# A change to a kernel

A Trainium2 kernel in raw Bass. Each change is traced through the code before it is run; then its result is given, and at the end why.

## The inputs

From the reference program:

~~~python
D_MODEL = 1024
BATCH = 1
SEQ = 1024
DEPTH = 1
D_MIX = D_MODEL
D_REC = D_MIX // 2
N_REC_BLOCKS = 8
REC_BLOCK = D_REC // N_REC_BLOCKS
CONV_WIDTH = 4
RGLRU_C = 8.0
D_ATT = D_MIX - D_REC
HEAD_DIM = 64
N_HEADS = D_ATT // HEAD_DIM
Q_BLOCK = 128
D_IN_PROJ = 2 * D_REC + 3 * D_ATT + N_HEADS
N_EXPERTS = 32
TOP_K = 4
D_EXPERT = D_MODEL
SWIGLU_LIMIT = 7.0
SWIGLU_ALPHA = 1.702
EXPERT_BLOCK = 128
EPS = 1e-6
kernel_name = "hybrid_rglru_fox_moe_layer"
_drawn_inputs = setup_inputs
def setup_inputs(seed: int = 0) -> dict:
    key = jax.random.key(seed)
    ks = jax.random.split(key, 24)
    f32 = jnp.float32
    L = DEPTH
    def nrm(k, shape, scale):
        return jax.random.normal(k, shape, f32) * scale
    a0 = jax.random.uniform(ks[9], (L, D_REC), f32, 0.9, 0.999)
    sig = a0 ** (1.0 / RGLRU_C)
    rg_lambda = jnp.log(sig) - jnp.log1p(-sig)
    return {
        "x": nrm(ks[0], (BATCH, SEQ, D_MODEL), 1.0),
        "ln1_w": 1.0 + nrm(ks[1], (L, D_MODEL), 0.02),
        "w_in": nrm(ks[2], (L, D_MODEL, D_IN_PROJ), D_MODEL ** -0.5),
        "conv_w": nrm(ks[3], (L, CONV_WIDTH, D_REC), CONV_WIDTH ** -0.5),
        "conv_b": nrm(ks[4], (L, D_REC), 0.02),
        "w_rg_a": nrm(ks[5], (L, N_REC_BLOCKS, REC_BLOCK, REC_BLOCK), REC_BLOCK ** -0.5),
        "b_rg_a": nrm(ks[6], (L, D_REC), 0.02),
        "w_rg_i": nrm(ks[7], (L, N_REC_BLOCKS, REC_BLOCK, REC_BLOCK), REC_BLOCK ** -0.5),
        "b_rg_i": nrm(ks[8], (L, D_REC), 0.02),
        "rg_lambda": rg_lambda,
        "b_forget": jax.random.uniform(ks[10], (L, N_HEADS), f32, 1.0, 4.0),
        "q_norm_w": 1.0 + nrm(ks[11], (L, HEAD_DIM), 0.02),
        "k_norm_w": 1.0 + nrm(ks[12], (L, HEAD_DIM), 0.02),
        "rec_out_norm_w": 1.0 + nrm(ks[13], (L, D_REC), 0.02),
        "attn_out_norm_w": 1.0 + nrm(ks[14], (L, D_ATT), 0.02),
        "w_out": nrm(ks[15], (L, D_MIX, D_MODEL), D_MIX ** -0.5),
        "ln2_w": 1.0 + nrm(ks[16], (L, D_MODEL), 0.02),
        "w_router": nrm(ks[17], (L, D_MODEL, N_EXPERTS), D_MODEL ** -0.5),
        "b_router": nrm(ks[18], (L, N_EXPERTS), 0.01),
        "w_gate_up": nrm(ks[19], (L, N_EXPERTS, D_MODEL, 2 * D_EXPERT), D_MODEL ** -0.5),
        "b_gate_up": nrm(ks[20], (L, N_EXPERTS, 2 * D_EXPERT), 0.02),
        "w_down": nrm(ks[21], (L, N_EXPERTS, D_EXPERT, D_MODEL), D_EXPERT ** -0.5),
        "b_down": nrm(ks[22], (L, N_EXPERTS, D_MODEL), 0.02),
    }
def setup_inputs(seed=0):
    import zlib
    import numpy as np
    out = dict(_drawn_inputs(seed))
    spreads = {}
    factors = {'b_rg_a': 4.714,
     'b_rg_i': 4.983,
     'q_norm_w': 2.759,
     'k_norm_w': 2.759,
     'b_gate_up': 6.825,
     'b_down': 7.832}
    for name, (base, spread) in spreads.items():
        noise = np.random.default_rng([zlib.crc32(name.encode()), seed]).standard_normal(out[name].shape)
        drawn = base * np.exp(spread * noise) if base else spread * noise
        out[name] = __import__('jax').numpy.asarray(drawn.astype(out[name].dtype))
    for name, factor in factors.items():
        out[name] = (out[name] * factor).astype(out[name].dtype)
    return out
~~~

## The kernel

This version passes the check below. Parts that the changes do not touch are left out, as marked.

~~~python
from contextlib import ExitStack
import concourse.bass as bass
from concourse import mybir
P = 128
D = 1024
S = 1024
T = S // P
KT = D // P
DR = 512
CT = DR // P
H, HD = 8, 64
TAPS = 4
E_, TOPK = 32, 4
CHUNK = 256
NB = CHUNK // P
# ... lines 16 to 20 left out
ITEMS = E_ + TOPK * S // CHUNK
# ... lines 22 to 27 left out
AX = mybir.AxisListType
# ... lines 29 to 33 left out
        self.eng, self.sem, self.n = eng, sem, 0
# ... lines 35 to 38 left out
def stage_a(nc, m, a):
    with ExitStack() as ctx:
        def at(name, shape, dt, off):
            return nc.alloc_sbuf_tensor_at("A_" + name, shape, dt, offset=m.base + off)
        def sem(name):
            m.done_sems.append(nc.alloc_semaphore(name="A_" + name))
            return m.done_sems[-1]
        def psum(name, shape):
            return ctx.enter_context(nc.psum_tensor("A_" + name, shape, F32))
# ... lines 48 to 52 left out
        w_hi = [at(f"w_hi{i}", [P, KT, P], F32R, o + 4 * KIB * (3 + i)) for i in range(2)]
# ... lines 54 to 131 left out
        block = ctx.enter_context(nc.Block())
# ... lines 133 to 192 left out
        def _(act):
            step = Chain(act, act_step)
            def split_hi(n):
                act.wait_ge(w_in_s[n % 3], 16 * (n // 3 + 1))
                if n < 16:
                    if n >= 2:
                        act.wait_ge(proj_s, n - 1)
                    act.activation(w_hi[n % 2][:], w_st[n % 3][:], ACT.Copy).then_inc(whi_s, 1)
# ... lines 201 to 234 left out
            def recur(c):
# ... lines 236 to 240 left out
                for b in range(2):
                    r, o_ = slice(b * HD, (b + 1) * HD), (b + 1) % 2 * HD
# ... lines 243 to 323 left out
        def _(dve):
            step = Chain(dve, dve_step)
            def split_lo(n):
                dve.wait_ge(whi_s, n + 1)
                hi = w_hi[n % 2][:] if n < 16 else v_hi[:, :, (n - 16) * P:(n - 15) * P]
                lo = w_lo[n % 2][:] if n < 16 else v_lo[:, :, (n - 16) * P:(n - 15) * P]
                dve.tensor_tensor(lo, w_st[n % 3][:], f32(hi), ALU.subtract).then_inc(wlo_s, 1)
# ... lines 331 to 352 left out
            def h_part(g):
                half, k = g // KT, g % KT
                dve.wait_ge(h_hi_s, g + 1)
                dve.scalar_tensor_tensor(out=h_lo[:, k, half * 512:(half + 1) * 512], in0=p_g[g % 2][:, g // 2 % 2, :],
                                         scalar=ln1[:, k:k + 1], in1=f32(h_hi[:, k, half * 512:(half + 1) * 512]),
                                         op0=ALU.mult, op1=ALU.subtract).then_inc(h_lo_s, 1)
# ... lines 359 to 408 left out
            for n in range(16):
# ... lines 410 to 435 left out
                elif n == 10:
                    log1p_exp(T * H, 2)
                    dve.tensor_tensor(m.logf[:], z, zlog, ALU.subtract).then_inc(logf_s, 1)
# ... lines 439 to 466 left out
            dve.tensor_tensor(rs[:], rs[:], rs_b[0:NR, :], ALU.subtract).then_inc(rest_s, 1)
            dve.wait_ge(mid_s, 1)
            dve.tensor_tensor(rs_b[64:64 + NR, :], rs[:], rs_b[32:32 + NR, :], ALU.subtract).then_inc(rest_s, 1)
            dve.wait_ge(c_hi_s, 1)
            dve.tensor_tensor(c_row[:], c_row[:], m.c_b[0:H, :], ALU.subtract).then_inc(c_rest, 1)
            dve.wait_ge(c_mid_s, 1)
            step(dve.tensor_tensor(m.c_b[64:64 + H, :], c_row[:], m.c_b[32:32 + H, :], ALU.subtract))
# ... lines 474 to 476 left out
        def _(pe):
            def three(out, hi, lo, xhi, xlo, first, last):
                pe.matmul(out, hi, xhi, start=first, stop=False)
                pe.matmul(out, hi, xlo, start=False, stop=False)
                return pe.matmul(out, lo, xhi, start=False, stop=last)
# ... lines 482 to 495 left out
            def project(n, half, k):
                r = slice(half * 512, (half + 1) * 512)
                return three(p_in[n % 2][:, half, :], w_hi[n % 2][:, k, :], w_lo[n % 2][:, k, :],
# ... lines 499 to 535 left out
            def gates(c):
# ... lines 537 to 542 left out
                for half in range(2):
                    for g, w in enumerate((wa, wi)):
                        for b in range(2):
                            r, o_ = slice(b * HD, (b + 1) * HD), (b + g) % 2 * HD
# ... lines 547 to 574 left out
            for n in range(2, 16):
                project_all(n)
                if n <= 8 and n % 2 == 0:
                    gates(n // 2 - 1)
# ... lines 579 to 591 left out
            for t in range(T):
                if t >= 4:
                    pe.wait_ge(v_act, t - 3)
                for k in range(KT):
                    r = slice(t * P, (t + 1) * P)
# ... lines 597 to 604 left out
def stage_b(nc, m, a):
    with ExitStack() as ctx:
        def at(name, shape, dt, off):
            return nc.alloc_sbuf_tensor_at("B_" + name, shape, dt, offset=m.base + off)
        def sem(name):
            return ctx.enter_context(nc.semaphore("B_" + name))
# ... lines 611 to 620 left out
        p_s = [ctx.enter_context(nc.psum_tensor(f"B_p_s{i}", [P, S], F32)) for i in range(2)]
        p_t = ctx.enter_context(nc.psum_tensor("B_p_t", [P, S], F32))
        p_o = [ctx.enter_context(nc.psum_tensor(f"B_p_o{i}", [P, DR], F32)) for i in range(2)]
# ... lines 624 to 644 left out
        def rows_of(q, side):
            i = blocks[q][side]
            return slice(i * P, (i + 1) * P)
        def out_at(side):
            return 2 * P * side
        def home_of(n):
            return p_o[1] if n % 4 >= 2 else p_t
# ... lines 652 to 655 left out
        def spread_home(h):
            if h < 2:
                return [p_s[h][:, 0:512], p_s[h][:, 512:S]]
            return [p_t[:, 0:512], p_t[:, 512:S]] if h % 2 == 0 else [p_o[0][:], p_o[1][:]]
        block = ctx.enter_context(nc.Block())
# ... lines 661 to 669 left out
        def _(pe):
# ... lines 671 to 680 left out
            def score_pair(n):
# ... lines 682 to 688 left out
                for c0 in range(0, L, 512):
                    c1 = min(c0 + 512, L)
                    for e in range(2):
                        r = slice(e * HD, (e + 1) * HD)
# ... lines 693 to 828 left out
        def _(dve):
# ... lines 830 to 835 left out
            def subtract(n):
# ... lines 837 to 846 left out
                dve.tensor_tensor_reduce(out=tile_of(n)[:, 0:L], in0=p_s[n % 2][:, 0:L], in1=c_key[:, h, 0:L],
                                         scale=1.0, scalar=-3.0e38, op0=ALU.subtract, op1=ALU.max,
# ... lines 849 to 876 left out
            subtract(0)
            subtract(1)
            key_rows(4)
            subtract(2)
            subtract(3)
# ... lines 882 to 884 left out
            for u in range(NU):
                n = 4 * u
                inverse(n + 2)
                if u + 1 < NU:
                    subtract(n + 4)
                    subtract(n + 5)
# ... lines 891 to 893 left out
                if u + 1 < NU:
                    subtract(n + 6)
                    subtract(n + 7)
# ... lines 897 to 902 left out
                if u % 2 and u // 2 < KT - 2:
                    k = u // 2
                    dve.wait_ge(wo_hi_s, k + 1)
                    dve.tensor_tensor(m.wo_lo[:, k, :], wo_raw[:, k, :], f32(m.wo_hi[:, k, :]),
                                      ALU.subtract).then_inc(wo_lo_s, 1)
# ... lines 908 to 911 left out
def stage_c(nc, m, a):
    with ExitStack() as ctx:
        def at(name, shape, dt, off):
            return nc.alloc_sbuf_tensor_at("C_" + name, shape, dt, offset=m.base + off)
        def sem(name):
            return ctx.enter_context(nc.semaphore("C_" + name))
# ... lines 918 to 931 left out
        p_m = [ctx.enter_context(nc.psum_tensor(f"C_p_m{i}", [P, 512], F32)) for i in range(2)]
        p_o = [ctx.enter_context(nc.psum_tensor(f"C_p_o{i}", [P, D], F32)) for i in range(2)]
        p_l = [ctx.enter_context(nc.psum_tensor(f"C_p_l{i}", [P, E_], F32)) for i in range(2)]
# ... lines 935 to 943 left out
        block = ctx.enter_context(nc.Block())
# ... lines 945 to 969 left out
        def _(pool):
            step = Chain(pool, pool_step)
            pool.wait_ge(mix_lo_s, CT)
            for ap, pattern, base, mult in ((m.iota_e, [[1, E_]], 0, 0), (m.iota_lo, [[1, P], [0, GROUP]], 0, 0),
                                            (m.iota_hi, [[1, NB * (ITEMS + 1)], [0, GROUP]], 0, 0),
                                            (m.row_no, [[P, T], [0, TOPK]], 1, 1),
                                            (m.spare, [[0, ITEMS + 1], [P, NB]], S, 1), (m.item_no, [[0, 1]], 0, 1),
                                            (m.limit, [[-FINE, NV + 1]], WIDTHS[1] + FINE, 0),
                                            (m.fulls, [[CHUNK, S // CHUNK]], CHUNK, 0)):
# ... lines 979 to 984 left out
            step(pool.memset(m.limit[:, 0:1], float(CHUNK)))
# ... lines 986 to 990 left out
        def _(act):
# ... lines 992 to 1000 left out
            for g in range(2 * CT):
                c, half = g % CT, g // CT
                r = slice(half * 512, (half + 1) * 512)
# ... lines 1004 to 1022 left out
        def _(dve):
            step = Chain(dve, dve_step)
            for c in range(CT):
                dve.wait_ge(mix_hi_s, c + 1)
                dve.tensor_tensor(mix_lo[:, c, :], m.rec[:, c, :], f32(mix_hi[:, c, :]), ALU.subtract).then_inc(mix_lo_s, 1)
            for half in range(2):
                r = slice(half * 512, (half + 1) * 512)
# ... lines 1030 to 1033 left out
                if half == 0:
                    for i in range(2):
                        k = KT - 2 + i
                        dve.wait_ge(wo_hi_s, i + 1)
                        dve.tensor_tensor(m.wo_lo[:, k, :], wo_raw[:, k, :], f32(m.wo_hi[:, k, :]),
                                          ALU.subtract).then_inc(wo_lo_s, 1)
                for c in range(CT):
                    dve.wait_ge(mix_hi_s, CT + 4 * half + c + 1)
                    dve.tensor_tensor(mix_lo[:, CT + c, r], m.att[:, c, r], f32(mix_hi[:, CT + c, r]),
                                      ALU.subtract).then_inc(mix_lo_s, 1)
            dve.wait_ge(in_s, 48)
            def logits(t):
# ... lines 1046 to 1048 left out
                q = slice(TOPK * t, TOPK * (t + 1))
# ... lines 1050 to 1054 left out
                step(dve.tensor_reduce(m.chosen_b[:, t, :], m.picked[:, q, :].rearrange("p k e -> p e k"), AX.X, ALU.max))
# ... lines 1056 to 1075 left out
        def _(pe):
            def part(t, ks):
                r = slice(t * P, (t + 1) * P)
                for half in range(2):
                    w = slice(half * 512, (half + 1) * 512)
# ... lines 1081 to 1141 left out
def stage_d(nc, m, a):
    NI = ITEMS + 1
    SLOTB = NB * NI
# ... lines 1145 to 1149 left out
    with ExitStack() as ctx:
# ... lines 1151 to 1163 left out
        def sem(name):
            return ctx.enter_context(nc.semaphore("D_" + name))
        ex, esum = at("ex", [P, T, TOPK], F32), at("esum", [P, T], F32)
        cnt, full, rem = (at(n, [P, E_], F32) for n in ("cnt", "full", "rem"))
        four = at("four", [P, S // CHUNK, E_], F32)
# ... lines 1169 to 1186 left out
        p_pos = ctx.enter_context(nc.psum_tensor("D_p_pos", [P, T, E_], F32))
        p_cnt = ctx.enter_context(nc.psum_tensor("D_p_cnt", [P, E_], F32))
        p_row = ctx.enter_context(nc.psum_tensor("D_p_row", [P, SLOTB], F32))
        p_gate = ctx.enter_context(nc.psum_tensor("D_p_gate", [P, 2, SLOTB], F32))
        p_b = ctx.enter_context(nc.psum_tensor("D_p_b", [P, 32, E_], F32))
        p_eid = ctx.enter_context(nc.psum_tensor("D_p_eid", [P, P], F32))
        p_warm = ctx.enter_context(nc.psum_tensor("D_p_warm", [P, 4 * P], F32))
# ... lines 1194 to 1196 left out
        bias_in, bias_mm, bias_s = sem("bias_in"), sem("bias_mm"), sem("bias_s")
        eid_s, eid_mm, items_s = sem("eid_s"), sem("eid_mm"), sem("items_s")
        rows_in_s, zeroed, idx_s = sem("rows_in_s"), sem("zeroed"), sem("idx_s")
        block = ctx.enter_context(nc.Block())
        @block.sync
        def _(sp):
# ... lines 1203 to 1205 left out
            e = sp.value_load(m.items[0:1, 0:1], min_val=0, max_val=E_ - 1)
# ... lines 1207 to 1209 left out
        def _(pool):
# ... lines 1211 to 1214 left out
            pool.tensor_copy(m.first_idx[:], m.rows_in[:, 0:NB]).then_inc(idx_s, 1)
            pool.wait_ge(idx_s, 1)
            for b in range(NB):
                pool.indirect_dma_start(m.first_rows[:, b, :], None, m.h2_d,
                                        bass.IndirectOffsetOnAxis(ap=m.first_idx[:, b:b + 1], axis=0),
                                        bounds_check=token_max, oob_is_err=False).then_inc(m.gathered, 16)
        @block.scalar
        def _(act):
# ... lines 1223 to 1225 left out
            act.activation(m.bias[:], p_b[:, 0:24, :].rearrange("p j e -> p e j"), ACT.Copy).then_inc(bias_s, 1)
        @block.vector
        def _(dve):
            step = Chain(dve, dve_step)
            dve.tensor_tensor(ex[:], m.top8[:, :, 0:TOPK], m.top8[:, :, 0:1].to_broadcast([P, T, TOPK]),
                              ALU.subtract).then_inc(gap_s, 1)
            dve.wait_ge(pos_mm, 1)
            step(dve.tensor_copy(cnt[:], p_cnt[:]))
            step(dve.tensor_tensor(four[:], cnt[:].unsqueeze(1).to_broadcast([P, S // CHUNK, E_]),
                                   m.fulls[:].unsqueeze(2).to_broadcast([P, S // CHUNK, E_]), ALU.is_ge))
            step(dve.tensor_reduce(full[:], four[:].rearrange("p q e -> p e q"), AX.X, ALU.add))
            step(dve.scalar_tensor_tensor(out=rem[:], in0=full[:], scalar=-float(CHUNK), in1=cnt[:],
# ... lines 1238 to 1240 left out
            step(dve.tensor_tensor(kind[:], over[:, 1:NV + 1, :], over[:, 0:NV, :], ALU.subtract))
# ... lines 1242 to 1248 left out
            step(dve.tensor_reduce(eid[:], over[:, 0:NV, :].rearrange("p v e -> p (v e)"), AX.X, ALU.add))
# ... lines 1250 to 1252 left out
            step(dve.tensor_scalar(full_rows[:], full[:], float(CHUNK), None, ALU.mult))
            step(dve.tensor_tensor(start[:], upto[:], share[:], ALU.subtract))
            step(dve.tensor_scalar(base_full[:], start[:, 0, :], float(CHUNK), None, ALU.mult))
            step(dve.tensor_tensor(start[:, 0, :], start[:, 0, :], full[:], ALU.add))
            step(dve.tensor_tensor(start[:], start[:], kind[:], ALU.mult))
            step(dve.tensor_reduce(jump[:], start[:].rearrange("p v e -> p e v"), AX.X, ALU.add))
            step(dve.scalar_tensor_tensor(out=jump[:], in0=jump[:], scalar=float(CHUNK), in1=base_full[:],
                                          op0=ALU.mult, op1=ALU.subtract))
            step(dve.tensor_tensor(jump[:], jump[:], full_rows[:], ALU.subtract))
# ... lines 1262 to 1271 left out
            step(dve.tensor_reduce(dest[:], slot_of[:], AX.X, ALU.add))
# ... lines 1273 to 1282 left out
            for g in range(0, NG, BATCH):
                at_g = slice(g, g + BATCH)
# ... lines 1285 to 1289 left out
            step(dve.tensor_reduce(esum[:], ex[:], AX.X, ALU.add))
# ... lines 1291 to 1299 left out
            step(dve.tensor_tensor(ex_lo[:], ex_q, ex_hi[:], ALU.subtract))
            for g in range(0, NG, BATCH):
                at_g = slice(g, g + BATCH)
# ... lines 1303 to 1312 left out
            step(dve.scalar_tensor_tensor(out=m.gates[:], in0=p_gate[:, 0, :], scalar=1.0 / UP, in1=low_part[:],
# ... lines 1314 to 1352 left out
def stage_e(nc, m, a, fast):
    SW, SX = (2.0 ** 8, 2.0 ** 4) if fast else (1.0, 2.0 ** 12)
    S1 = SW * SX
# ... lines 1356 to 1358 left out
    tag = "E" if fast else "G"
    NC = 12
    NG = 8
    CW = 256
    RI = 4
    RING = 6
    NP = 4
    FREE = 2
# ... lines 1367 to 1370 left out
    with ExitStack() as ctx:
        def at(name, shape, dt, off):
            return nc.alloc_sbuf_tensor_at(tag + "_" + name, shape, dt, offset=m.base + off)
        def sem(name):
            return ctx.enter_context(nc.semaphore(tag + "_" + name))
        w_st = m.w_st if fast else [at(f"w_st{i}", [P, KT, 2 * CW], F32, 16 * KIB * i) for i in range(NSLOT)]
        o = 16 * NSLOT
        if fast:
            hi_at, lo_at = [o + 4 * i for i in range(RI)] + [180, 184], [o + 4 * (RI + i) for i in range(RI)] + [194, 198]
            w_hi = [at(f"w_hi{i}", [P, KT, CW], F16, hi_at[i] * KIB) for i in range(RING)]
            w_lo = [at(f"w_lo{i}", [P, KT, CW], F16, lo_at[i] * KIB) for i in range(RING)]
        o += 8 * RI
        if fast:
            x_hi, x_lo = (at(n, [P, KT, CHUNK], F16, (o + 4 * i) * KIB) for i, n in enumerate(("x_hi", "x_lo")))
        else:
            x_f = at("x_f", [P, KT, CHUNK], F32, o * KIB)
        o += 8
        a_f = at("a_f", [P, KT, CHUNK], F32, o * KIB)
        if fast:
            a_hi, a_lo = (at(n, [P, KT, CHUNK], F16, (o + 4 * i) * KIB) for i, n in enumerate(("a_hi", "a_lo")))
        rows = at("rows", [P, NB, D], F32, 144 * KIB)
        y_t = at("y_t", [P, KT, CHUNK], F32, 152 * KIB)
        y_rows = at("y_rows", [P, NB, D], F32, 160 * KIB)
        gate, sig, up = ([at(f"{n}{i}", [P, 2, CHUNK], F32, (168 + 4 * q + 2 * i) * KIB) for i in range(2)]
                         for q, n in enumerate(("gate", "sig", "up")))
        bias = at("bias", [P, 24], F32, 202 * KIB)
        gates = at("gates", [P, NB], F32, 202 * KIB + 128)
        idx_in = at("idx_in", [P, NB], U32, 202 * KIB + 192)
        idx_out = at("idx_out", [P, NB], U32, 202 * KIB + 256)
        total, total_all, peak, peak_min = (at(n, [P, NC], F32, 203 * KIB + 64 * i)
                                            for i, n in enumerate(("total", "total_all", "peak", "peak_min")))
        warm = at("warm", [P, 1], F32, 202 * KIB + 704)
        out_of = at("out_of", [P, 4], F32, 202 * KIB + 512)
        ln2 = at("ln2", [P, KT], F32, 202 * KIB + 576)
        ln2_peak = at("ln2_peak", [P, 1], F32, 202 * KIB + 640)
        p_g, p_u, p_d, p_t = ([ctx.enter_context(nc.psum_tensor(f"{tag}_{n}{i}", [P, 2, 256], F32)) for i in range(2)]
                              for n in ("p_g", "p_u", "p_d", "p_t"))
        w_in = m.w_in if fast else [sem(f"w_in{i}") for i in range(NSLOT)]
        hi_s, lo_s, gu_mm, d_mm = sem("hi_s"), sem("lo_s"), sem("gu_mm"), sem("d_mm")
# ... lines 1410 to 1417 stand in the diff
            "peak_s", "fold_s", "ln2_in", "judge_s", "bad_s", "bad_mm"))
        x_out_s = x_lo_s if fast else x_hi_s
        down_hi_s, down_lo_s, down_peak_s, act_s, act_hi_s = (sem(n) for n in (
            "down_hi_s", "down_lo_s", "down_peak_s", "act_s", "act_hi_s"))
        def staged(c):
            return w_st[slot(c)][:, :, part(c) * CW:(part(c) + 1) * CW]
        def blocks(w):
            return -(-w // P)
        def x_step(w):
            return NP // (2 * blocks(w))
        def x_bank(g, first):
            return p_d[g - 2] if first and g >= 2 else p_t[g % 2]
        def halves(w):
            return fast and w >= HALVES
# ... lines 1432 to 1434 left out
        def border(eng, v):
            return eng.value_load(m.bounds[0:1, v:v + 1], min_val=0, max_val=ITEMS - 1)
        def early_borders(eng):
            return [border(eng, v) for v in range(EARLY)] if fast else []
        def by_class(eng, n_items, early, body):
            if not fast:
                with eng.Fori(0, n_items) as i:
                    body(i, CHUNK)
# ... lines 1443 to 1459 left out
        def expert(eng, i):
            return eng.value_load(m.items[0:1, bass.ds(i, 1)], min_val=0, max_val=E_ - 1)
        def count(eng):
            return eng.value_load((m.n_items if fast else m.n_redo)[0:1, 0:1], min_val=1 if fast else 0, max_val=ITEMS - 1)
        def if_any(eng, n_items, body):
            if fast:
                body()
            else:
                with eng.If(n_items > 0):
                    body()
        block = ctx.enter_context(nc.Block())
        @block.sync
        def _(sp):
            def load(e, q):
                sp.dma_start(w_st[q][:], weights_of(a, e, q)).then_inc(w_in[q], 16)
            if fast:
# ... lines 1476 to 1479 left out
            n_items = count(sp)
            def run():
                if fast:
# ... lines 1483 to 1502 left out
                def load_down(i, e_next):
                    sp.wait_ge(down_lo_s, NP * i + 2)
                    load(e_next, 4)
                    sp.wait_ge(down_lo_s, NP * i + 4)
                    load(e_next, 5)
                if fast:
                    n_wide = sp.value_load(m.n_wide[0:1, 0:1], min_val=0, max_val=ITEMS - 1)
# ... lines 1510 to 1516 left out
                    with sp.If(n_items - 1 > n_wide):
                        with sp.Fori(n_wide, n_items - 1) as i:
# ... lines 1519 to 1523 left out
                else:
                    with sp.Fori(0, n_items - 1) as i:
# ... lines 1526 to 1529 left out
                        sp.wait_ge(d_mm, NP * i + 2)
                        load(e_next, 4)
                        sp.wait_ge(d_mm, NP * i + 4)
                        load(e_next, 5)
                once, ahead = sp.snap(16 * n_items), sp.snap(16 * n_items + 16)
                for q in range(NSLOT):
                    sp.wait_ge(w_in[q], ahead if fast and q < 2 else once)
                sp.sem_inc(gone_s, 1)
            if_any(sp, n_items, run)
        @block.gpsimd
        def _(pool):
            def gather(i, k):
                pool.tensor_copy(idx_in[:], m.rows_in[:, bass.ds(i * NB, NB)]).then_inc(idx_s, 1)
                pool.wait_ge(idx_s, k)
                pool.sem_inc(gone_s, 1)
                for b in range(NB):
# ... lines 1546 to 1553 stand in the diff
                                            y_rows[:, b, :], None, bounds_check=token_max, oob_is_err=False,
                                            compute_op=ALU.add).then_inc(scattered, 16)
            n_items = count(pool)
# ... lines 1557 to 1562 stand in the diff
                    pool.sem_inc(cleared, 1)
                    pool.sem_inc(idx_s, 1)
                    pool.sem_inc(gone_s, 1)
                else:
                    pool.memset(rows[:], 0.0).then_inc(cleared, 1)
                    pool.wait_ge(cleared, 1)
                    gather(0, 1)
                pool.iota(idx_out[:], pattern=[[P, NB]], base=S, channel_multiplier=1).then_inc(cleared, 1)
                pool.wait_ge(cleared, 2)
                pool.memset(warm[:], 0.0).then_inc(warm_s, 1)
                pool.wait_ge(warm_s, 1)
                pool.memset(gates[:], 0.0).then_inc(gates_s, 1)
                pool.wait_ge(gates_s, 1)
                pool.memset(y_t[:], 0.0).then_inc(yt_s, FREE)
                pool.wait_ge(yt_s, FREE)
                pool.memset(y_rows[:], 0.0).then_inc(y_rows_s, FREE)
                pool.wait_ge(y_rows_s, FREE)
                pool.sem_inc(gate_s, FREE)
                pool.sem_inc(up_s, FREE)
                pool.wait_ge(x_mm, NP)
                pool.wait_ge(gathered, 16 * NB)
                gather(1, 2)
                def body(i, w):
                    send(i)
                    pool.tensor_copy(gates[:], m.gates[:, bass.ds(i * NB, NB)]).then_inc(gates_s, 1)
                    pool.wait_ge(x_mm, NP * (i + 2))
                    pool.wait_ge(gathered, 16 * NB * (i + 2))
                    gather(i + 2, 2 * i + 3)
                    pool.wait_ge(scattered, 16 * NB * (i + 1))
# ... lines 1592 to 1602 stand in the diff
                act.activation(w_hi[r][:], staged(c), ACT.Copy, scale=SW).then_inc(hi_s if c < NG else down_hi_s, 1)
            def x_part(i, g, w, first=False):
                act.wait_ge(x_mm, NP * i + x_step(w) * (g + 1))
                k0, b = 4 * (g % 2), g // 2
                n = min(w - b * P, P)
                act.activation((x_hi if fast else x_f)[:, k0:k0 + 4, b * P:b * P + n],
                               x_bank(g, first)[:].rearrange("p a (b n) -> p (a b) n", n=P)[:, :, 0:n], ACT.Copy, scale=SX
                               ).then_inc(x_hi_s, x_step(w))
            def y_part(i, j, nb):
                act.wait_ge(y_mm, NP * i + (j + 2) % NP + 1)
                if j == 0:
                    act.wait_ge(scattered, 16 * NB * (i + 1))
                act.wait_ge(gates_s, i + (2 if j < 2 else 1))
                for b in range(nb):
                    ins = act.activation(y_rows[:, b, j * CW:(j + 1) * CW], p_t[j % 2][:, b, :], ACT.Copy,
                                         scale=gates[:, b:b + 1])
                ins.then_inc(y_rows_s, 1)
            any_items = None if fast else count(act)
            def run():
                if fast:
                    act.wait_ge(w_in[slot(0)], 16)
                    split_hi(0, 0)
                for g in range(NP):
                    x_part(0, g, CHUNK, True)
                if fast:
# ... lines 1628 to 1630 left out
                n_items = count(act)
                early = early_borders(act)
                def body(i, w):
                    def sigmoid(j):
                        act.wait_ge(gate_s, FREE + NP * i + j + 1)
                        act.activation(sig[j % 2][:, :, 0:w], gate[j % 2][:, :, 0:w], ACT.Sigmoid, scale=ALPHA / S1
                                       ).then_inc(sig_s, 1)
                    def y_bias(j):
                        if j == 0:
                            act.wait_ge(bias_s, i + 1)
                        act.wait_ge(d_mm, NP * i + j + 1)
                        if fast and not halves(w) and j % 2 == 1:
                            act.sem_inc(down_lo_s, 2)
# ... lines 1644 to 1648 left out
                    def activated_hi(j):
                        act.wait_ge(act_s, NP * i + j + 1)
# ... lines 1651 to 1657 left out
                    for c in range(NG):
# ... lines 1659 to 1667 left out
                        else:
                            act.wait_ge(gu_mm, NG * i + c + 1)
                            if fast:
# ... lines 1671 to 1673 left out
                        if c < 2:
                            y_part(i, 2 + c, NB)
# ... lines 1676 to 1680 left out
                    for g in range(2, 2 * blocks(w)):
                        x_part(i + 1, g, w)
                    y_bias(0)
                    if halves(w):
                        act.wait_ge(gu_mm, NG * i + NG)
                        next_hi(1)
                    y_bias(1)
                    if halves(w):
                        next_hi(2)
                    y_bias(2)
                    y_part(i, 0, blocks(w))
                    if halves(w):
                        next_hi(3)
# ... lines 1694 to 1707 stand in the diff
                    largest()
                dve.scalar_tensor_tensor(out=w_lo[r][:], in0=staged(c), scalar=SW, in1=w_hi[r][:],
                                         op0=ALU.mult, op1=ALU.subtract,
                                         accum_out=total[:, c:c + 1]).then_inc(lo_s if c < NG else down_lo_s, 1)
                if not first:
                    largest()
            def fold(k, wide):
                dve.wait_ge(fold_s, 2 * k)
                dve.wait_ge(peak_s, NG * k)
                dve.wait_ge(down_peak_s, NP * (k + 1) if wide else NP)
                dve.tensor_tensor(total_all[:], total_all[:], total[:], ALU.add).then_inc(fold_s, 1)
                dve.tensor_tensor(peak_min[:], peak_min[:], peak[:], ALU.min).then_inc(fold_s, 1)
            def x_part(i, g, w, first=False):
# ... lines 1721 to 1732 stand in the diff
                if fast:
                    dve.memset(total_all[:], 0.0).then_inc(fold_s, 1)
                    dve.memset(peak_min[:], 1.0).then_inc(fold_s, 1)
                    dve.memset(total[:, NG:NC], 0.0).then_inc(down_peak_s, 2)
                    dve.memset(peak[:, NG:NC], 1.0).then_inc(down_peak_s, 2)
                    split_lo(1, 0, 0, True)
                    for g in range(NP):
                        x_part(0, g, CHUNK, True)
                    for c in range(1, RI):
                        split_lo(c + 1, c, c, True)
                def body(i, w):
                    e = expert(dve, i)
                    dve.wait_ge(yt_s, FREE + NP * i)
# ... lines 1746 to 1748 left out
                    dve.tensor_copy(bias[:, 16:24], of_expert[:, 16:24]).then_inc(bias_s, 1)
                    def clip_gate(j):
                        if j == 0:
                            dve.wait_ge(bias_s, i + 1)
# ... lines 1753 to 1757 left out
                    def gate_times_sig(j):
                        dve.wait_ge(sig_s, NP * i + j + 1)
# ... lines 1760 to 1768 left out
                    def product(j):
                        dve.wait_ge(prod_s, NP * i + j + 1)
                        dve.wait_ge(up_s, FREE + NP * i + j + 1)
                        if j == 0:
                            dve.wait_ge(d_mm, NP * i)
# ... lines 1774 to 1777 left out
                    def activated_lo(j):
                        dve.wait_ge(act_hi_s, NP * i + j + 1)
                        dve.scalar_tensor_tensor(out=a_lo[:, 2 * j:2 * j + 2, 0:w], in0=up[j % 2][:, :, 0:w],
                                                 scalar=SA / S1 / S1, in1=a_hi[:, 2 * j:2 * j + 2, 0:w],
                                                 op0=ALU.mult, op1=ALU.subtract).then_inc(a_s, 1)
                    for c in range(NG):
# ... lines 1784 to 1789 left out
                        if halves(w):
                            cc = c + RI
                            split_lo(NG * i + cc + 1 if cc < NG else NP * i + cc - NG + 1, cc, ring(cc, w))
                            if c % 2 == 1:
                                activated_lo(j)
                        elif fast:
# ... lines 1796 to 1799 left out
                        if c % 2 == 0:
                            gate_times_sig(j)
                    if halves(w):
                        fold(i + 1, True)
                        dve.wait_ge(fold_s, 2 * (i + 2))
                    if halves(w):
                        x_part(i + 1, 0, w)
                        x_part(i + 1, 1, w)
                        split_lo(NG * (i + 1) + 1, 0, 0, True)
                        x_part(i + 1, 2, w)
                        x_part(i + 1, 3, w)
                        for c in range(1, RI):
                            split_lo(NG * (i + 1) + c + 1, c, c, True)
                    elif fast:
# ... lines 1814 to 1819 stand in the diff
                        dve.wait_ge(judge_s, k)
                    dve.wait_ge(fold_s, 2 * (n_items + 1))
                    dve.wait_ge(ln2_in, 16)
                    judge(dve.tensor_scalar(total_all[:], total_all[:], 0.0, 0.0, ALU.mult, ALU.is_equal), 1)
                    judge(dve.tensor_reduce(out_of[:, 1:2], peak_min[:], AX.X, ALU.min), 2)
                    judge(dve.tensor_reduce(ln2_peak[:], ln2[:], AX.X, ALU.max, apply_absolute_value=True), 3)
                    judge(dve.tensor_scalar(out_of[:, 2:3], ln2_peak[:], LN_HIGH, None, ALU.is_gt), 4)
                    judge(dve.tensor_scalar(out_of[:, 3:4], ln2_peak[:], LN_LOW, None, ALU.is_lt), 5)
                    judge(dve.tensor_reduce(out_of[:, 0:1], total_all[:], AX.X, ALU.add), 6)
# ... lines 1829 to 1834 stand in the diff
            if_any(dve, n_items, run)
        @block.tensor
        def _(pe):
            def turn_rows(i, g, w, free=None):
                if g == 0:
                    pe.wait_ge(gathered, 16 * NB * (i + 1))
                if free:
                    free()
                bank = x_bank(g, free is None)
                for q in range(4):
                    k = 4 * (g % 2) + q
                    ins = pe.transpose(bank[:, q // 2, (q % 2) * P:(q % 2 + 1) * P],
                                       rows[:, g // 2, k * P:(k + 1) * P], m.ident[:])
                ins.then_inc(x_mm, x_step(w))
            def turn_y(i, j, w):
                nb = blocks(w)
                if j < 2:
                    pe.wait_ge(yt_s, FREE + NP * i + j + 1)
                    pe.wait_ge(x_out_s, NP * (i + 1) + x_step(w) * (2 * nb - 1 + j))
                else:
                    pe.wait_ge(yt_s, FREE + NP * i + j - 3)
                    pe.wait_ge(y_rows_s, FREE + NP * i + j - 3)
                for b in range(nb):
                    for h in range(2):
                        ins = pe.transpose(p_t[j % 2][:, b, h * P:(h + 1) * P],
                                           y_t[:, 2 * j + h, b * P:(b + 1) * P], m.ident[:])
# ... lines 1861 to 1870 stand in the diff
                                  m.ident_b[:].unsqueeze(1).to_broadcast([P, 4, P]), start=True, stop=True)
                def body(i, w):
                    def split_chunk(c, banks, hi, lo, k0=0, k1=KT):
                        for h in range(2):
                            for k in range(k0, k1):
                                o_ = banks[:, h, 0:w]
                                wh = w_hi[ring(c, w)][:, k, h * P:(h + 1) * P]
                                wl = w_lo[ring(c, w)][:, k, h * P:(h + 1) * P]
                                pe.matmul(o_, wh, hi[:, k, 0:w], start=h == 0 and k == 0, stop=False,
                                          skip_group_check=True)
                                pe.matmul(o_, wh, lo[:, k, 0:w], start=False, stop=False, skip_group_check=True)
                                ins = pe.matmul(o_, wl, hi[:, k, 0:w], start=False, stop=k == KT - 1,
                                                skip_group_check=True)
                        if k1 == KT:
                            ins.then_inc(gu_mm if c < NG else d_mm, 1)
                    def whole_chunk(c, banks, x, k0=0, k1=KT):
                        for h in range(2):
                            for k in range(k0, k1):
# ... lines 1889 to 1892 left out
                    pe.wait_ge(x_out_s, NP * (i + 1))
                    for c in range(NG):
                        j = c // 2
                        pe.wait_ge(gate_s if c % 2 == 0 else up_s, NP * i + j + 1)
                        banks = (p_g if c % 2 == 0 else p_u)[j % 2]
                        if fast:
                            pe.wait_ge(lo_s, NG * i + c + 1)
                            split_chunk(c, banks, x_hi, x_lo)
# ... lines 1901 to 1903 left out
                        if c < 2:
                            turn_y(i, 2 + c, CHUNK)
                    for g in range(2):
                        turn_rows(i + 1, g, w, lambda: pe.wait_ge(y_rows_s, FREE + NP * i + 1 + g))
                    def down(j, k0=0, k1=KT):
                        if halves(w):
                            split_chunk(NG + j, p_d[j % 2], a_hi, a_lo, k0, k1)
                        else:
                            whole_chunk(NG + j, p_d[j % 2], a_f, k0, k1)
                    def down_lo_sy(j):
                        if halves(w):
                            pe.wait_ge(down_lo_s, NP * i + j + 1)
                        else:
                            pe.wait_ge(w_in[slot(NG + j)], 16 * (i + 1))
                        pe.wait_ge(yt_s, NP * i + j + 1)
                    down_lo_sy(0)
                    pe.wait_ge(a_s, NP * i + 3)
# ... lines 1921 to 1923 left out
                    pe.wait_ge(a_s, NP * i + 4)
                    down(0, 6, KT)
                    for g in range(2, 2 * blocks(w)):
                        turn_rows(i + 1, g, w, lambda: pe.wait_ge(x_out_s, NP * (i + 1) + g - 1))
                    down(1, 6, KT)
                    for j in range(2, NP):
# ... lines 1930 to 1932 left out
                by_class(pe, n_items, early, body)
                turn_y(n_items, 2, CHUNK)
                turn_y(n_items, 3, CHUNK)
                if fast:
# ... lines 1937 to 1941 left out
def build(nc, a, stages="ABCDEF"):
# ... lines 1943 to 1965 left out
    NI = ITEMS + 1
    o = 188 * KIB
    m.bias = at("bias", [P, E_, 24], F32, o)
    m.rows_in = at("rows_in", [P, NB * NI], U32, o + 3 * KIB)
    m.rows_out = at("rows_out", [P, NB * NI], U32, o + 3 * KIB + 512)
    m.gates = at("gates", [P, NB * NI], F32, o + 4 * KIB)
    m.items = at("items", [1, NI + 1], I32, o + 4 * KIB + 512)
    m.bounds = at("bounds", [1, NV], I32, o + 5 * KIB)
    m.n_items = m.bounds[:, NV - 1:NV]
# ... lines 1975 to 1989 left out
    m.iota_lo, m.iota_hi = table("iota_lo", [P, P, GROUP], F16), table("iota_hi", [P, NB * NI, GROUP], F16)
    m.row_no = table("row_no", [P, T * TOPK], F16)
    m.spare = table("spare", [P, NI, NB], F32)
    m.item_no, m.limit = table("item_no", [P, 1], F32), table("limit", [P, NV + 1], F32)
    m.fulls = table("fulls", [P, S // CHUNK], F32)
# ... lines 1995 to 1997 left out
    m.first_rows = at("first_rows", [P, NB, D], F32, 144 * KIB)
    m.first_idx = at("first_idx", [P, NB], U32, 202 * KIB + 192)
    o = 204 * KIB
    m.row_sum = at("row_sum", [P, T * H], F32, o + 2304)
    m.c_b = at("c_b", [3 * 32, S], BF16, 188 * KIB)
    m.sel = at("sel", [3 * 32, H], BF16, o + 2880)
    if "A" in stages:
        stage_a(nc, m, a)
        nc.clear_and_free_semaphores(m.done_sems)
        with nc.Block():
            pass
    if "B" in stages:
        stage_b(nc, m, a)
    if "C" in stages:
        stage_c(nc, m, a)
    with ExitStack() as ctx:
# ... lines 2014 to 2019 stand in the diff
            stage_e(nc, m, a, True)
            stage_e(nc, m, a, False)
    return m
_INS = ["x", "ln1_w", "w_in", "conv_w", "conv_b", "w_rg_a", "b_rg_a", "w_rg_i", "b_rg_i", "rg_lambda", "b_forget",
        "q_norm_w", "k_norm_w", "rec_out_norm_w", "attn_out_norm_w", "w_out", "ln2_w", "w_router", "b_router",
        "w_gate_up", "b_gate_up", "w_down", "b_down"]
def kernel(**inputs):
    import numpy as np
    import concourse.bacc as bacc
    from concourse.bass_utils import run_bass_kernel_spmd
    nc = bacc.Bacc("TRN2", target_bir_lowering=False, num_devices=1)
    arrays, args = {}, Memory()
    for name in _INS:
# ... lines 2033 to 2039 left out
~~~

## The check

Each version is built for the chip and then run in the instruction-level simulator with its race detector on. The run must end, and the outputs must be finite and agree with the reference within bounds. A version can fail by a data race, a semaphore race, a deadlock, NaN or inf, wrong values, a read of memory that it has not written, or a refusal by the build. The simulator fills memory that was never written with NaN and refuses most reads of bytes that still belong to an earlier tile.

## Change 1, to the kernel above

~~~diff
--- before.py
+++ after.py
@@ -1410,8 +1410,8 @@
         gate_s, up_s, yt_s, y_rows_s = sem("gate_s"), sem("up_s"), sem("yt_s"), sem("y_rows_s")
         sig_s, prod_s, a_s = sem("sig_s"), sem("prod_s"), sem("a_s")
         x_mm, x_hi_s, x_lo_s, y_mm = sem("x_mm"), sem("x_hi_s"), sem("x_lo_s"), sem("y_mm")
-        gathered, scattered = m.gathered if fast else sem("gathered"), sem("scattered")
-        bias_s, gates_s, idx_s = sem("bias_s"), sem("gates_s"), sem("idx_s")
+        gathered, scattered = (m.gathered, m.scattered) if fast else (sem("gathered"), sem("scattered"))
+        bias_s, gates_s, idx_s, last_rows_s = sem("bias_s"), sem("gates_s"), sem("idx_s"), sem("last_rows_s")
         restored = sem("restored")
         cleared, gone_s, warm_s = sem("cleared"), sem("gone_s"), sem("warm_s")
         peak_s, fold_s, ln2_in, judge_s, bad_s, bad_mm = (sem(n) for n in (
@@ -1546,8 +1546,12 @@
                     pool.indirect_dma_start(rows[:, b, :], None, m.h2_d, bass.IndirectOffsetOnAxis(ap=idx_in[:, b:b + 1], axis=0),
                                             bounds_check=token_max, oob_is_err=False).then_inc(gathered, 16)
             token_max = pool.to_reg(S - 1)
-            def send(i):
-                pool.wait_ge(y_rows_s, FREE + NP * i + 2)
+            def send(i, last=False):
+                if last:
+                    pool.wait_ge(y_rows_s, FREE + NP * i)
+                    pool.wait_ge(last_rows_s, 2)
+                else:
+                    pool.wait_ge(y_rows_s, FREE + NP * i + 2)
                 pool.sem_inc(gone_s, 1)
                 for b in range(NB):
                     pool.indirect_dma_start(a.out[0], bass.IndirectOffsetOnAxis(ap=idx_out[:, b:b + 1], axis=0),
@@ -1557,6 +1561,8 @@
             early = early_borders(pool)
             def run():
                 if not fast:
+                    pool.wait_ge(m.scattered, 16 * NB * (n_sent + 1))
+                    pool.sem_inc(gone_s, 1)
                     pool.dma_start(a.out[0], m.x2_d).then_inc(restored, 16)
                     pool.wait_ge(restored, 16)
                 if fast:
@@ -1592,11 +1598,17 @@
                     pool.tensor_copy(idx_out[:], m.rows_out[:, bass.ds(i * NB, NB)]).then_inc(idx_s, 1)
                     pool.wait_ge(idx_s, 2 * i + 4)
                 by_class(pool, n_items, early, body)
-                send(n_items)
+                send(n_items, True)
                 pool.wait_ge(gathered, 16 * NB * (n_items + 2))
-                pool.wait_ge(scattered, 16 * NB * (n_items + 1))
+                if not fast:
+                    pool.wait_ge(scattered, 16 * NB * (n_items + 1))
                 pool.sem_inc(gone_s, 1)
+            if not fast:
+                n_sent = pool.value_load(m.n_items[0:1, 0:1], min_val=1, max_val=ITEMS - 1)
             if_any(pool, n_items, run)
+            if not fast:
+                pool.wait_ge(m.scattered, 16 * NB * (n_sent + 1))
+                pool.sem_inc(gone_s, 1)
         @block.scalar
         def _(act):
             def split_hi(c, r):
@@ -1694,14 +1706,12 @@
                     y_bias(3)
                     y_part(i, 1, blocks(w))
                 by_class(act, n_items, early, body)
-                y_part(n_items, 2, NB)
-                y_part(n_items, 3, NB)
             if_any(act, any_items, run)
         @block.vector
         def _(dve):
             def split_lo(k, c, r, first=False):
                 def largest():
-                    dve.tensor_reduce(peak[:, c:c + 1], w_hi[r][:, :, 0:8], AX.XY, ALU.max,
+                    dve.tensor_reduce(peak[:, c:c + 1], w_hi[r][:, :, 0:1], AX.XY, ALU.max,
                                       apply_absolute_value=True).then_inc(peak_s if c < NG else down_peak_s, 1)
                 dve.wait_ge(hi_s if c < NG else down_hi_s, k)
                 if first:
@@ -1721,12 +1731,10 @@
                 dve.wait_ge(x_hi_s, NP * i + x_step(w) * (g + 1))
                 b = g // 2
                 n = min(w - b * P, P)
-                for h in range(2):
-                    q = 4 * (g % 2) + 2 * h
-                    r = (slice(None), slice(q, q + 2), slice(b * P, b * P + n))
-                    ins = dve.scalar_tensor_tensor(out=x_lo[r], in0=x_bank(g, first)[:, h, :].rearrange("p (b n) -> p b n", n=P)[:, :, 0:n],
-                                                   scalar=SX, in1=x_hi[r], op0=ALU.mult, op1=ALU.subtract)
-                ins.then_inc(x_lo_s, x_step(w))
+                k0 = 4 * (g % 2)
+                r = (slice(None), slice(k0, k0 + 4), slice(b * P, b * P + n))
+                dve.scalar_tensor_tensor(out=x_lo[r], in0=x_bank(g, first)[:].rearrange("p a (b n) -> p (a b) n", n=P)[:, :, 0:n],
+                                         scalar=SX, in1=x_hi[r], op0=ALU.mult, op1=ALU.subtract).then_inc(x_lo_s, x_step(w))
             n_items = count(dve)
             early = early_borders(dve)
             def run():
@@ -1814,6 +1822,16 @@
                         for g in range(2 * blocks(w)):
                             x_part(i + 1, g, w)
                 by_class(dve, n_items, early, body)
+                def last_rows(j):
+                    dve.wait_ge(y_mm, NP * n_items + j - 1)
+                    dve.wait_ge(gates_s, n_items + 1)
+                    for b in range(NB):
+                        ins = dve.tensor_scalar(y_rows[:, b, j * CW:(j + 1) * CW], p_t[j % 2][:, b, :], gates[:, b:b + 1],
+                                                None, ALU.mult)
+                    ins.then_inc(last_rows_s, 1)
+                if not fast:
+                    last_rows(2)
+                    last_rows(3)
                 if fast:
                     def judge(ins, k):
                         ins.then_inc(judge_s, 1)
@@ -1829,6 +1847,8 @@
                     judge(dve.tensor_scalar(out_of[:, 0:1], out_of[:, 0:1], NC - 0.5, None, ALU.is_lt), 7)
                     judge(dve.tensor_scalar(out_of[:, 1:2], out_of[:, 1:2], LOW, None, ALU.is_lt), 8)
                     dve.tensor_reduce(ln2_peak[:], out_of[:], AX.X, ALU.add).then_inc(bad_s, 1)
+                    last_rows(2)
+                    last_rows(3)
                     dve.wait_ge(bad_mm, 1)
                     judge(dve.tensor_scalar(ln2_peak[0:1, :], p_g[0][0:1, 0, 0:1], 0.5, None, ALU.is_gt), 9)
                     judge(dve.tensor_tensor(m.n_redo[:], ln2_peak[0:1, :], m.n_items[:], ALU.mult), 10)
@@ -1861,10 +1881,12 @@
                 ins.then_inc(y_mm, 1)
             any_items = None if fast else count(pe)
             def run():
-                for g in range(NP):
-                    turn_rows(0, g, CHUNK)
+                turn_rows(0, 0, CHUNK)
+                turn_rows(0, 1, CHUNK)
                 n_items = count(pe)
                 early = early_borders(pe)
+                turn_rows(0, 2, CHUNK)
+                turn_rows(0, 3, CHUNK)
                 if fast:
                     for _ in range(4):
                         pe.matmul(p_u[1][:].rearrange("p a n -> p (a n)"), m.ident_b[:],
@@ -2014,6 +2036,7 @@
         m.w_st = [at(f"E_w_st{q}", [P, KT, 512], F32, 16 * KIB * q) for q in range(NSLOT)]
         m.w_in = [ctx.enter_context(nc.semaphore(f"E_w_in{q}")) for q in range(NSLOT)]
         m.gathered = ctx.enter_context(nc.semaphore("E_gathered"))
+        m.scattered = ctx.enter_context(nc.semaphore("E_scattered"))
         if "D" in stages:
             stage_d(nc, m, a)
         if "E" in stages:
~~~

### Trace

1. The hunks in order.
   - Semaphores: `scattered` becomes `m.scattered` in the fast stage; `last_rows_s` is new.
   - `send` gains `last`.
   - The redo stage waits on `m.scattered` before restoring `a.out`.
   - The pool tail: `send(n_items, True)`, the fast drain of `scattered` is dropped, `n_sent` is new, and the redo block ends with an unconditional wait.
   - ACT loses `y_part(n_items, 2)` and `y_part(n_items, 3)`.
   - `largest` reads columns 0:1 instead of 0:8.
   - DVE `x_part` becomes one instruction over four k.
   - DVE gains `last_rows`, touching `y_rows`, `p_t`, `gates`.
   - PE reads its registers between `turn_rows` 1 and 2.
   - `E_scattered` is allocated in the outer context.

2. Counts in `last_rows`. The removed `y_part(n, j)` waited for `y_mm` at `NP*n + (j+2)%NP + 1`: 4n+1 for j=2, 4n+2 for j=3. The new wait, `NP * n_items + j - 1`, gives 4n+1 and 4n+2. The banks are `p_t[0]` and `p_t[1]`, as `turn_y(n_items, 2)` and `(n_items, 3)` fill them. The counts agree.

3. Gates. The pool memset brings `gates_s` to 1, body(0) to 2, body(n-1) to n+1. `last_rows` waits for n+1, and `gates` then holds item n-1, whose columns these are. The gates copy of body(n-1) is the last in the stage, so nothing overwrites it under the DVE read. Closed.

4. Can DVE overwrite columns 512:1024 of `y_rows` while the scatter before it still reads them? DVE itself does not wait on `scattered`. PE `turn_y(n, 2)` waits for `y_rows_s` at `FREE + 4n - 1` = 4n+1. Pool gives 2, and each body gives 4 in the order 2, 3, 0, 1, so 4n+1 is `y_part(n-1, 0)`. That part waits for `scattered` at 16·2·n, the full count of sends 0..n-1. The chain is DMA completion, ACT, PE, `y_mm`, DVE. For n=1 the value is 5 = 2+3, after `scattered` reaches 32. The earlier ACT writes of the same columns are included in that count. Closed by `act.wait_ge(scattered, 16 * NB * (i + 1))`.

5. The last send. ACT now ends at `FREE + 4n`; the old threshold `FREE + 4n + 2` would never be met. The new branch waits for `FREE + NP * i`, which is 4n+2 and covers columns 0:512, and for `last_rows_s` at 2. Each `last_rows` call increments once, on the b=1 instruction, in DVE's FIFO. Both halves are ready before the scatter. No other printed line waits for a higher `y_rows_s`: `turn_y(n, 3)` needs 4n+2, which body(n-1) supplies.

6. Cycle on DVE or PE? In the fast stage DVE issues the judges, increments `bad_s`, then runs `last_rows`, then waits for `bad_mm`. The judges wait for `fold_s`, `ln2_in` and `judge_s`, none of which depends on the final send in the printed lines. PE issues both last `turn_y` before its tail, so `y_mm` does not need `bad_s`. The tail of PE is left out, but DVE reads its result from `p_g[0]`, a different bank from both `p_t`. While DVE reads `p_t[0]`, PE may write `p_t[1]`, also another bank. In the redo stage `last_rows` directly follows the bodies. No cycle appears.

7. Bank sharing at the handover. Could `x_part` still read `p_t[0]` when `turn_y(n, 2)` writes it? That write follows `y_part(n-1, 0)`, which follows `turn_y(n-1, 0)`, which waited on `x_out_s` for the last even group. For `p_t[1]` the same holds through `turn_y(n-1, 1)`. The Trainium skill requires separation by bank and quadrant for DVE and ACT too; it is kept.

8. Pool's own code in the fast stage ends with scatters in flight. They read `y_rows` at 160–168 KiB and perhaps `idx_out` at 202 KiB + 256, and write `a.out`. Redo SP loads fill 0–96 KiB if six slots, as q runs to 5. `x_f` is 128–136, `a_f` 136–144, `rows` 144–152, `y_t` 152–160, and `bias` ends at 202 KiB + 96. None overlaps. The redo `y_rows` and `idx_out` writes by pool come after `pool.wait_ge(m.scattered, ...)`, and ACT's first write to `y_rows` needs `y_mm`, thus `y_rows_s` and `yt_s` from those pool memsets. The restore DMA to `a.out` is behind the same wait.

9. The drained count. Sends 0..n-1 in the bodies and one more give n+1 sends of two DMAs, 32(n+1), equal to `16 * NB * (n_sent + 1)`. With n=1 it is 64; with n=47, 1536. The Trainium skill says only a DMA's full increment means the data landed, and the total of all sends is waited for. `m.n_items` lies at 193 KiB; the extra rings occupy 180–188 and 194–202 KiB, so it survives. `n_sent` is assigned before `if_any` calls `run`, outside the If, so it is valid on both paths. If nothing is redone, the unconditional wait still drains before the outer context releases `m.scattered`.

10. Could the expression computed inside the If be reused stale after it? Both uses are built from `n_sent`, loaded before the branch. Whether the builder keeps a derived register across it is not printed; no printed line shows it does.

11. `largest`: `w_hi[r][:, :, 0:1]` is [P, 8, 1], reduced over XY to [P, 1]. `peak_s` counts are unchanged. Eight samples instead of 64 lower the minimum. Weights have scale 1/32·256 = 8; over roughly 49,000 draws the lowest maximum of eight is near 0.3 sigma, about 2.5. `LOW` is left out. If it tripped, the redo stage would recompute the result in fp32, so values stay right either way.

12. DVE `x_part`: in0 from [P, 2, 256] becomes [P, 4, n], with bank offset 256a + 128b against k0 + 2a + b. PE writes `bank[:, q // 2, (q % 2) * P...]` for k = 4(g%2)+q, the same order. Output and in1 are [P, 4, n]. One PSUM input and one SBUF input are legal, and `x_lo_s` still rises by `x_step(w)`.

13. PE reordering: groups 0 and 1 use `p_t`, 2 and 3 use `p_d`. The register reads in between touch items data finished earlier and wait for nothing new. `x_mm` still reaches 4. `last_rows` uses `tensor_scalar` with PSUM fp32 in and a [P, 1] SBUF scalar, which is legal on VectorE. Two or three extra semaphores are small growth.

14. The riskiest new access is the DVE write to `y_rows` beside the preceding scatter; the ACT wait on `scattered`, carried through `y_rows_s` and `y_mm`, closes it. The scatters that Pool no longer waits for in the fast stage are covered by the two waits on `m.scattered`. The forecast is a pass, with some doubt over the register expression across the If.

Verdict before the run: it passes the check (chance of passing: 86 in 100).

### Result

The version passed the check. It also gave the right result on a Trainium2 chip.

## Why change 1 passed

A near version failed with a semaphore race:

~~~text
SemaphoreRace: PE (I-19529) waits for semaphore $185 E_y_rows_s >= 130, which can be met by Activation (I-8865) (incremented it to 130) and also by DVE (I-11468) (incremented it to 131): on hardware the wait may pass after either.
~~~

From that version to this one:

~~~diff
--- before.py
+++ after.py
@@ -1412,5 +1412,5 @@
         x_mm, x_hi_s, x_lo_s, y_mm = sem("x_mm"), sem("x_hi_s"), sem("x_lo_s"), sem("y_mm")
         gathered, scattered = (m.gathered, m.scattered) if fast else (sem("gathered"), sem("scattered"))
-        bias_s, gates_s, idx_s = sem("bias_s"), sem("gates_s"), sem("idx_s")
+        bias_s, gates_s, idx_s, last_rows_s = sem("bias_s"), sem("gates_s"), sem("idx_s"), sem("last_rows_s")
         restored = sem("restored")
         cleared, gone_s, warm_s = sem("cleared"), sem("gone_s"), sem("warm_s")
@@ -1547,6 +1547,10 @@
                                             bounds_check=token_max, oob_is_err=False).then_inc(gathered, 16)
             token_max = pool.to_reg(S - 1)
-            def send(i):
-                pool.wait_ge(y_rows_s, FREE + NP * i + 2)
+            def send(i, last=False):
+                if last:
+                    pool.wait_ge(y_rows_s, FREE + NP * i)
+                    pool.wait_ge(last_rows_s, 2)
+                else:
+                    pool.wait_ge(y_rows_s, FREE + NP * i + 2)
                 pool.sem_inc(gone_s, 1)
                 for b in range(NB):
@@ -1595,5 +1599,5 @@
                     pool.wait_ge(idx_s, 2 * i + 4)
                 by_class(pool, n_items, early, body)
-                send(n_items)
+                send(n_items, True)
                 pool.wait_ge(gathered, 16 * NB * (n_items + 2))
                 if not fast:
@@ -1825,5 +1829,5 @@
                         ins = dve.tensor_scalar(y_rows[:, b, j * CW:(j + 1) * CW], p_t[j % 2][:, b, :], gates[:, b:b + 1],
                                                 None, ALU.mult)
-                    ins.then_inc(y_rows_s, 1)
+                    ins.then_inc(last_rows_s, 1)
                 if not fast:
                     last_rows(2)
~~~

The easiest place to break is the last pair of output chunks, which DVE now finishes while PE still waits on ACT's count. PE's `turn_y(n_items, 3, CHUNK)` waits for `y_rows_s` at `FREE + NP * i + j - 3`, which is 4n+2, before it overwrites `p_t[1]`. That value must mean that ACT's `y_part(i, 1, blocks(w))` of the last item has read the bank.

In the near version `last_rows` ended in `ins.then_inc(y_rows_s, 1)`. Its first call needs `gates_s` at n+1 and `y_mm` at 4n+1, the latter from `turn_y(n_items, 2, CHUNK)`, which itself needs `y_rows_s` only at 4n+1. So DVE's increment and ACT's last one were both free to make 4n+2. The message shows this at 130, which is 2 + 4·32: ACT brought it to 130, DVE to 131, and the wait may pass after either. Passing after DVE's would let PE write `p_t[1]` under ACT's read.

Here `ins.then_inc(last_rows_s, 1)` keeps DVE off that semaphore. After the pool memset, only ACT raises `y_rows_s`, in its queue order. The last `send` waits for both counts: `FREE + NP * i` for columns 0:512 and `last_rows_s` at 2 for columns 512:1024. The deciding rule, that a wait must not be satisfiable by an increment that it does not count and that is ordered neither after the wait nor after the increments it counts, fits the message.

The trace in hindsight. The forecast was right. Step 5 decided it: it recounts ACT's final value as 4n+2, sees that `turn_y(n, 3)` takes exactly that from the last body, and shows the final send waiting on both counts. It does not ask what happens if DVE raises `y_rows_s`, the fault that the separate semaphore prevents; step 14 ranks the `y_rows` overwrite as riskiest instead. Step 10 left the reuse of `n_sent` across the If open, and step 11 left the unprinted `LOW` open, holding the values right on either side of it. Step 6 rested on the unprinted tail of PE and step 8 on an assumed six slots. The pass shows that none of these points broke the simulated run, though not whether the redo stage ran, and the chip run gave the right result.

To carry over. When work moves from one engine to another, check every remaining wait on the semaphore that the old engine raised. If the new engine's increment could reach the same value and is ordered neither after the wait nor after the old engine's increments that the wait counts, the two need such an order, separate counts, or a wait for the total that counts both, and a consumer that needs both results must wait for both, directly or through a chain of waits.
